# Rebalancing the top-k threshold search of the sparse-attention stage: rounds run before the attention loop, and the steps at which finished key masks are built

A Trainium2 kernel in raw Bass, reviewed for correctness before it was run.

## The reference

~~~python
import math
import jax, jax.numpy as jnp
from jax import lax
import numpy as np
D_MODEL = 1024
BATCH = 1
SEQ = 1024
DEPTH = 2
CHUNK = 64
N_MIXERS = 2
EPS = 1e-6
A_HEADS = 16
A_HEAD_DIM = 64
A_Q_RANK = 256
A_KV_RANK = 128
IDX_HEADS = 8
IDX_DIM = 64
TOPK_MAX = 256
Q_BLOCK = 128
A_PROJ = A_Q_RANK + A_KV_RANK + IDX_DIM + IDX_HEADS
B_HEAD = 64
B_HEADS = D_MODEL // B_HEAD
DECAY_RANK = 64
AAA_RANK = 64
GATE_RANK = 128
GN_EPS = 64e-5
D_FF = 2816
CONV_W = 3
N_A = (DEPTH + 1) // 2
N_B = DEPTH // 2
kernel_name = 'hybrid_dsa_rwkv7_convffn_adaln'
def rms_norm(x, g, eps=EPS):
    xf = x.astype(jnp.float32)
    y = xf * lax.rsqrt(jnp.mean(xf * xf, axis=-1, keepdims=True) + eps)
    return (y * g.astype(jnp.float32)).astype(x.dtype)
def layer_norm(x, g, b, eps=EPS):
    xf = x.astype(jnp.float32)
    mu = jnp.mean(xf, axis=-1, keepdims=True)
    var = jnp.mean(jnp.square(xf - mu), axis=-1, keepdims=True)
    y = (xf - mu) * lax.rsqrt(var + eps)
    return (y * g.astype(jnp.float32) + b.astype(jnp.float32)).astype(x.dtype)
def alibi_slopes(n):
    return jnp.power(2.0, -8.0 * jnp.arange(1, n + 1, dtype=jnp.float32) / n)
def dsa_mixer(h, w_in, q_norm, kv_norm, kidx_g, kidx_b, w_uq, w_qi, w_uk, w_uv, w_o):
    B, S, _ = h.shape
    proj = h @ w_in
    s1, s2, s3 = A_Q_RANK, A_Q_RANK + A_KV_RANK, A_Q_RANK + A_KV_RANK + IDX_DIM
    q_lat, c_kv, k_idx, w_idx = proj[..., :s1], proj[..., s1:s2], proj[..., s2:s3], proj[..., s3:]
    q_lat = rms_norm(q_lat, q_norm)
    c_kv = rms_norm(c_kv, kv_norm)
    k_idx = layer_norm(k_idx, kidx_g, kidx_b)
    q = (q_lat @ w_uq).reshape(B, S, A_HEADS, A_HEAD_DIM)
    q_abs = jnp.einsum('bshd,hcd->bshc', q, w_uk) * (A_HEAD_DIM ** -0.5)
    q_idx = (q_lat @ w_qi).reshape(B, S, IDX_HEADS, IDX_DIM)
    w_idx = w_idx * (IDX_HEADS ** -0.5 * IDX_DIM ** -0.5)
    k_top = min(TOPK_MAX, S // 4)
    key_chunk = jnp.arange(S) // CHUNK
    slopes = alibi_slopes(A_HEADS)
    nb = S // Q_BLOCK
    def to_blocks(t):
        return t.reshape(B, nb, Q_BLOCK, *t.shape[2:]).swapaxes(0, 1)
    def block(args):
        qa, qi, wi, start = args
        qpos = start + jnp.arange(Q_BLOCK)
        qchunk = qpos // CHUNK
        rel = jax.nn.relu(jnp.einsum('bqhd,bsd->bqhs', qi, k_idx))
        score = jnp.einsum('bqh,bqhs->bqs', wi, rel).astype(jnp.float32)
        admissible = key_chunk[None, :] <= qchunk[:, None]
        score = jnp.where(admissible[None], score, -jnp.inf)
        _, idx = lax.top_k(score, k_top)
        ckv_sel = jax.vmap(lambda cb, ib: cb[ib])(c_kv, idx)
        valid = (idx // CHUNK) <= qchunk[None, :, None]
        dist = jnp.abs(qpos[None, :, None] - idx).astype(jnp.float32)
        logits = jnp.einsum('bqhc,bqkc->bqhk', qa, ckv_sel).astype(jnp.float32)
        logits = logits - slopes[None, None, :, None] * dist[:, :, None, :]
        logits = jnp.where(valid[:, :, None, :], logits, -jnp.inf)
        p = jax.nn.softmax(logits, axis=-1).astype(ckv_sel.dtype)
        return jnp.einsum('bqhk,bqkc->bqhc', p, ckv_sel)
    starts = jnp.arange(nb) * Q_BLOCK
    o_lat = lax.map(block, (to_blocks(q_abs), to_blocks(q_idx), to_blocks(w_idx), starts))
    o_lat = o_lat.swapaxes(0, 1).reshape(B, S, A_HEADS, A_KV_RANK)
    o = jnp.einsum('bshc,hcd->bshd', o_lat, w_uv).reshape(B, S, A_HEADS * A_HEAD_DIM)
    return o @ w_o
def rwkv7_mixer(h, mu, w_r, w_k, w_v, w_o, w0, w1, w2, a0, a1, a2, g1, g2,
                k_k, k_a, r_k, gn_g, gn_b):
    B, S, D = h.shape
    H, N = B_HEADS, B_HEAD
    f32 = jnp.float32
    h_prev = jnp.pad(h, ((0, 0), (1, 0), (0, 0)))[:, :-1]
    dx = h_prev - h
    xr, xw, xk, xv, xa, xg = h + dx * mu[:, None, None, :]
    r = xr @ w_r
    k = xk @ w_k
    v = xv @ w_v
    w_log = -jax.nn.softplus(-(w0 + jnp.tanh(xw @ w1) @ w2)) - 0.5
    decay = jnp.exp(-jnp.exp(w_log.astype(f32)))
    a = jax.nn.sigmoid(a0 + (xa @ a1) @ a2)
    g = jax.nn.sigmoid(xg @ g1) @ g2
    kk = (k * k_k).reshape(B, S, H, N).astype(f32)
    kk = kk / jnp.maximum(jnp.sqrt(jnp.sum(kk * kk, axis=-1, keepdims=True)), 1e-12)
    k = k * (1 + (a - 1) * k_a)
    def seq_major(t):
        return t.reshape(B, S, H, N).transpose(1, 0, 2, 3).astype(f32)
    xs = (seq_major(r), seq_major(decay), seq_major(k), seq_major(v),
          kk.transpose(1, 0, 2, 3), seq_major(a))
    def step(state, inp):
        r_t, w_t, k_t, v_t, kk_t, a_t = inp
        sa = jnp.einsum('bhvk,bhk->bhv', state, -kk_t)
        state = (state * w_t[:, :, None, :]
                 + sa[..., None] * (kk_t * a_t)[:, :, None, :]
                 + v_t[..., None] * k_t[:, :, None, :])
        y = jnp.einsum('bhvk,bhk->bhv', state, r_t)
        return state, y
    state0 = jnp.zeros((B, H, N, N), f32)
    _, y = lax.scan(step, state0, xs)
    y = y.transpose(1, 0, 2, 3)
    mu_y = jnp.mean(y, axis=-1, keepdims=True)
    var_y = jnp.mean(jnp.square(y - mu_y), axis=-1, keepdims=True)
    y = (y - mu_y) * lax.rsqrt(var_y + GN_EPS)
    y = y * gn_g.reshape(H, N).astype(f32) + gn_b.reshape(H, N).astype(f32)
    rh, kh, vh = (t.reshape(B, S, H, N).astype(f32) for t in (r, k, v))
    y = y + jnp.sum(rh * kh * r_k.astype(f32), axis=-1, keepdims=True) * vh
    y = y.reshape(B, S, D).astype(h.dtype) * g
    return y @ w_o
def conv_ffn(h, w_up, conv_w, conv_b, w_down):
    u = h @ w_up
    c2 = u.shape[-1]
    u = lax.conv_general_dilated(u, conv_w[:, None, :].astype(u.dtype), window_strides=(1,),
                                 padding=[(CONV_W - 1, 0)],
                                 dimension_numbers=('NWC', 'WIO', 'NWC'),
                                 feature_group_count=c2) + conv_b
    ug, uv = u[..., :D_FF], u[..., D_FF:]
    return (jax.nn.silu(ug) * uv) @ w_down
def setup_inputs(seed: int = 0) -> dict:
    key = jax.random.key(seed)
    ks = iter(jax.random.split(key, 48))
    f32 = jnp.float32
    D = D_MODEL
    H, dh, C = A_HEADS, A_HEAD_DIM, A_KV_RANK
    def nrm(shape, scale):
        return jax.random.normal(next(ks), shape, f32) * scale
    def gain(shape):
        return 1.0 + nrm(shape, 0.05)
    return {
        'x': nrm((BATCH, SEQ, D), 1.0),
        'c': nrm((BATCH, D), 1.0),
        'ada_w': nrm((DEPTH, D, 6 * D), 0.5 * D ** -0.5),
        'ada_b': nrm((DEPTH, 6 * D), 0.02),
        'norm_mix': gain((DEPTH, D)),
        'norm_ffn': gain((DEPTH, D)),
        'norm_final': gain((D,)),
        'a_w_in': nrm((N_A, D, A_PROJ), D ** -0.5),
        'a_q_norm': gain((N_A, A_Q_RANK)),
        'a_kv_norm': gain((N_A, C)),
        'a_kidx_g': gain((N_A, IDX_DIM)),
        'a_kidx_b': nrm((N_A, IDX_DIM), 0.02),
        'a_w_uq': nrm((N_A, A_Q_RANK, H * dh), A_Q_RANK ** -0.5),
        'a_w_qi': nrm((N_A, A_Q_RANK, IDX_HEADS * IDX_DIM), A_Q_RANK ** -0.5),
        'a_w_uk': nrm((N_A, H, C, dh), C ** -0.5),
        'a_w_uv': nrm((N_A, H, C, dh), C ** -0.5),
        'a_w_o': nrm((N_A, H * dh, D), (H * dh) ** -0.5),
        'b_mu': jax.random.uniform(next(ks), (N_B, 6, D), f32),
        'b_w_r': nrm((N_B, D, D), D ** -0.5),
        'b_w_k': nrm((N_B, D, D), D ** -0.5),
        'b_w_v': nrm((N_B, D, D), D ** -0.5),
        'b_w_o': nrm((N_B, D, D), D ** -0.5),
        'b_w0': nrm((N_B, D), 0.5),
        'b_w1': nrm((N_B, D, DECAY_RANK), D ** -0.5),
        'b_w2': nrm((N_B, DECAY_RANK, D), 0.5 * DECAY_RANK ** -0.5),
        'b_a0': nrm((N_B, D), 0.1),
        'b_a1': nrm((N_B, D, AAA_RANK), D ** -0.5),
        'b_a2': nrm((N_B, AAA_RANK, D), 0.5 * AAA_RANK ** -0.5),
        'b_g1': nrm((N_B, D, GATE_RANK), D ** -0.5),
        'b_g2': nrm((N_B, GATE_RANK, D), GATE_RANK ** -0.5),
        'b_k_k': 0.85 + nrm((N_B, D), 0.05),
        'b_k_a': gain((N_B, D)),
        'b_r_k': nrm((N_B, B_HEADS, B_HEAD), 0.1),
        'b_gn_g': gain((N_B, D)),
        'b_gn_b': nrm((N_B, D), 0.02),
        'f_w_up': nrm((DEPTH, D, 2 * D_FF), D ** -0.5),
        'f_conv_w': nrm((DEPTH, CONV_W, 2 * D_FF), 0.6),
        'f_conv_b': nrm((DEPTH, 2 * D_FF), 0.02),
        'f_w_down': nrm((DEPTH, D_FF, D), D_FF ** -0.5),
    }
def reference(x, c, ada_w, ada_b, norm_mix, norm_ffn, norm_final,
              a_w_in, a_q_norm, a_kv_norm, a_kidx_g, a_kidx_b, a_w_uq, a_w_qi, a_w_uk, a_w_uv, a_w_o,
              b_mu, b_w_r, b_w_k, b_w_v, b_w_o, b_w0, b_w1, b_w2, b_a0, b_a1, b_a2, b_g1, b_g2,
              b_k_k, b_k_a, b_r_k, b_gn_g, b_gn_b,
              f_w_up, f_conv_w, f_conv_b, f_w_down):
    h = x
    c_act = jax.nn.silu(c)
    for i in range(DEPTH):
        mod = (c_act @ ada_w[i] + ada_b[i])[:, None, :]
        sh_m, sc_m, g_m, sh_f, sc_f, g_f = jnp.split(mod, 6, axis=-1)
        hn = rms_norm(h, norm_mix[i]) * (1 + sc_m) + sh_m
        j = i // N_MIXERS
        if i % N_MIXERS == 0:
            y = dsa_mixer(hn, a_w_in[j], a_q_norm[j], a_kv_norm[j], a_kidx_g[j], a_kidx_b[j],
                          a_w_uq[j], a_w_qi[j], a_w_uk[j], a_w_uv[j], a_w_o[j])
        else:
            y = rwkv7_mixer(hn, b_mu[j], b_w_r[j], b_w_k[j], b_w_v[j], b_w_o[j],
                            b_w0[j], b_w1[j], b_w2[j], b_a0[j], b_a1[j], b_a2[j],
                            b_g1[j], b_g2[j], b_k_k[j], b_k_a[j], b_r_k[j], b_gn_g[j], b_gn_b[j])
        h = h + g_m * y
        hn = rms_norm(h, norm_ffn[i]) * (1 + sc_f) + sh_f
        h = h + g_f * conv_ffn(hn, f_w_up[i], f_conv_w[i], f_conv_b[i], f_w_down[i])
    return rms_norm(h, norm_final)
_drawn_inputs = setup_inputs
def setup_inputs(seed=0):
    import zlib
    import numpy as np
    out = dict(_drawn_inputs(seed))
    spreads = {}
    factors = {'a_q_norm': 2.908,
     'a_kv_norm': 6.264,
     'a_kidx_b': 5.265,
     'b_w1': 4.368,
     'b_w2': 4.084,
     'b_a0': 5.909,
     'b_k_k': 200.0,
     'b_k_a': 5.175,
     'b_gn_g': 27.645,
     'b_gn_b': 38.073,
     'f_conv_b': 6.689,
     'norm_ffn': 4.375}
    for name, (base, spread) in spreads.items():
        noise = np.random.default_rng([zlib.crc32(name.encode()), seed]).standard_normal(out[name].shape)
        drawn = base * np.exp(spread * noise) if base else spread * noise
        out[name] = __import__('jax').numpy.asarray(drawn.astype(out[name].dtype))
    for name, factor in factors.items():
        out[name] = (out[name] * factor).astype(out[name].dtype)
    return out
~~~

## The kernel before

This version deadlocked:

~~~text
DeadlockException: Deadlock detected!
simulate(): machine quiescent with 24 timeline(s) still parked — deadlock:
  core 0 I-1043: parked on SemWait { wait: SyncWait { sync_type: semaphore, id: 105, ant_name: Some("w_used"), wait_mode: sem_ge_imm, wait_value: Some(7), wait_reg: None }, receive_overhead_ns: 35 }
  core 0 I-1045: parked on DeviceAcquire { device: Engine { engine: Pool, component: WAIT_STAGE }, role: OTHER, parts: DeviceParts { mask: 65535, mode: 0 } }
  core 0 I-1046: parked on DeviceAcquire { device: Engine { engine: Pool, component: WAIT_STAGE }, role: OTHER, parts: DeviceParts { mask: 65535, mode: 0 } }
  core 0 I-1048: parked on DeviceAcquire { device: Engine { engine: Pool, component: WAIT_STAGE }, role: OTHER, parts: DeviceParts { mask: 65535, mode: 0 } }
  core 0 I-1050: parked on DeviceAcquire { device: Engine { engine: Pool, component: WAIT_STAGE }, role: OTHER, parts: DeviceParts { mask: 65535, mode: 0 } }
  core 0 I-178: parked on SemWait { wait: SyncWait { sync_type: semaphore, id: 104, ant_name: Some("w_split"), wait_mode: sem_ge_imm, wait_value: Some(9), wait_reg: None }, receive_overhead_ns: 0 }
  core 0 I-18874: parked on DeviceAcquire { device: Engine { engine: Activation, component: WAIT_STAGE }, role: OTHER, parts: DeviceParts { mask: 65535, mode: 0 } }
  core 0 I-18874: parked on SemWait { wait: SyncWait { sync_type: semaphore, id: 188, ant_name: Some("d_x_min"), wait_mode: sem_ge_imm, wait_value: Some(33), wait_reg: None }, receive_overhead_ns: 8 }
[cut]
~~~

Parts that the change does not touch are left out, as marked.

~~~python
from collections import namedtuple
from contextlib import ExitStack
import concourse.bass as bass
from concourse import mybir
F32 = mybir.dt.float32
F32R = mybir.dt.float32r
U8 = mybir.dt.uint8
I32 = mybir.dt.int32
I16 = mybir.dt.int16
BF16 = mybir.dt.bfloat16
ACT = mybir.ActivationFunctionType
ALU = mybir.AluOpType
AX_X = mybir.AxisListType.X
P = 128
S = 1024
D = 1024
KT = D // P
TT = S // P
HALF = 512
NH = S // HALF
PAIRS = KT
CHUNK = 64
EPS = 1e-6
GN_EPS = 64e-5
A_HEADS, A_DH = 16, 64
Q_RANK, KV_RANK = 256, 128
IDX_HEADS, IDX_DIM = 8, 64
TOPK = 256
A_PROJ = Q_RANK + KV_RANK + IDX_DIM + IDX_HEADS
D_FF = 2816
FT = D_FF // P
CONV_W = 3
FF_TILES = 2
PARTS = FT // FF_TILES
UNSELECTED = 1e30
INADMISSIBLE = -2e38
TAKEN = -3e38
PARAM_ROWS = [
# ... lines 39 to 56 left out
PCOL, PTILES, NPCOL = param_columns()
class Kern:
    pass
def alloc(k, stack):
    nc = k.nc
    k.sb = lambda name, shape, dt=F32: stack.enter_context(nc.sbuf_tensor(name, shape, dt))
    k.sem = lambda name: stack.enter_context(nc.semaphore(name))
# ... lines 64 to 70 left out
    k.ps = [stack.enter_context(nc.psum_tensor(f"ps{i}", [P, S], F32)) for i in range(4)]
# ... lines 72 to 174 left out
def setup_stage(k, a):
    nc = k.nc
    RING = 8
    sems, owned = ExitStack(), []
    def sem(name):
        owned.append(sems.enter_context(nc.semaphore(name)))
        return owned[-1]
    with ExitStack() as st:
        sb = lambda name, shape, dt=F32: st.enter_context(nc.sbuf_tensor(name, shape, dt))
# ... lines 184 to 372 left out
def norm_stage(k, gain, layer=None, which=None, hi=None, lo=None, plain=None, keep=None, t=None):
# ... lines 374 to 385 left out
    with ExitStack() as own:
        st = keep or own
        t = t or [st.enter_context(k.nc.sbuf_tensor(f"nm_t{n}_{i}", [P, S], F32)) for i in range(2)] if modulated else None
        small = st.enter_context(k.nc.sbuf_tensor(f"nm_small{n}", [P, 3, TT], F32))
# ... lines 390 to 447 left out
def ffn_stage(k, a, layer):
# ... lines 449 to 453 left out
    with ExitStack() as st:
        sb = lambda name, shape, dt=F32: st.enter_context(nc.sbuf_tensor(f"{name}_{layer}", shape, dt))
# ... lines 456 to 482 left out
    UPS = 2 * FF_TILES
    STEP = UPS + KT
# ... lines 485 to 582 left out
    def pe_part(pe):
# ... lines 584 to 587 left out
        with pe.Fori(0, PARTS // 2) as i:
            for q in range(2):
                T, O = i * (2 * FF_TILES) + (tiles0 + q * FF_TILES), i * (2 * KT) + (outs0 + q * KT)
# ... lines 591 to 723 left out
def dsa_stage(k, a):
    nc = k.nc
    perm, early, scratch = ExitStack(), ExitStack(), ExitStack()
    sb = lambda st, name, shape, dt=F32: st.enter_context(nc.sbuf_tensor("d_" + name, shape, dt))
    before = 3 * k.stages
    spill = nc.dram_tensor("dsa_h", (KT, P, S), F32, kind="Internal").ap()
# ... lines 730 to 783 left out
    sem = {n: sems.enter_context(nc.semaphore("d_" + n)) for n in (
# ... lines 785 to 792 left out
    m_landed = [sems.enter_context(nc.semaphore(f"d_m_landed{i}")) for i in range(3)]
# ... lines 794 to 807 left out
    BATCHES = ((2, 3, 4, 5), (6, 7))
    BITS = 32
    SIGNED = (5,)
    COMMON = 20
    SEARCHES = (((2, 3, 4), 5, 0, BITS), ((6, 7), None, 0, COMMON), ((6,), None, COMMON, BITS), ((7,), None, COMMON, BITS))
# ... lines 813 to 816 left out
    def signs_at(i, r):
        return r if i == 0 else BITS
    def flips_at(i, r):
        return step_of(i, r) + signs_at(i, r)
# ... lines 821 to 951 left out
    NP = TT * PAIRS
    GROUPS = NP // 4
# ... lines 954 to 1028 left out
    AHEAD = len(U1)
# ... lines 1030 to 1075 left out
                else:
                    for t in range(2):
                        last = pe.matmul(out[:, cols], w_uq[:, t, m * P:(m + 1) * P], q_lat[:, t, cols],
                                         start=t == 0, stop=t == 1)
            last.then_inc(sem["pre_ps"], 1)
        pe.wait_ge(sem["relu1"], 2 * n)
        for m in range(4):
            for t in range(2):
                last = pe.matmul(bank(m)[:, 0:2 * P], w_qi[:, t, m * P:(m + 1) * P], q_lat[:, t, 6 * P:8 * P],
                                 start=t == 0, stop=t == 1)
            last.then_inc(sem["qi_ps"], 1)
        for A in range(NP + 2):
            if A == 0:
                pe.wait_ge(sem["qi_sb"], 8)
            if A < NP:
                qk_pe(pe, A)
            if 0 <= A - 1 < NP:
                transposes_pe(pe, A - 1)
            if A >= 2:
                values_pe(pe, A - 2)
            if A % 4 == 0 and A:
                sums_pe(pe, A // 4 - 1)
            if A < 4 * NU2:
                index2_pe(pe, A)
            if 0 <= A - 1 < 4 * NU2:
                weigh2_pe(pe, A - 1)
    def transposes_act(act, A):
        for e in range(2):
            for j in range(chunks(A)):
                c, t0, t1 = chunk0(A, e) + j, 4 * j, min(4 * j + 4, blocks(A))
                act.wait_ge(sem["t_ps"], c + 1)
                if A >= 2:
                    act.wait_ge(sem["pv"], A - 1)
                act.activation(p_t[A % 2][e][:, t0:t1, :].rearrange("p t q -> p (t q)"),
                               bank(4 + c % 2)[:, 0:(t1 - t0) * P], ACT.Copy).then_inc(sem["t_sb"], 1)
    def sums_act(act, g):
        c = sum_chunk(g)
        act.wait_ge(sem["t_ps"], c + 1)
        if g:
            act.wait_ge(sem["o_sb"], g)
        act.activation(rbc, bank(4 + c % 2), ACT.Copy).then_inc(sem["t_sb"], 1)
    def exp_act(act, A):
        n = keys(A // PAIRS)
        for e in range(2):
            h = 2 * (A % PAIRS) + e
            act.wait_ge(sem["x_min"], 2 * A + e + 1)
            act.activation(x[A % 2][e][:, 0:n], x[A % 2][e][:, 0:n], ACT.Exp, bias=small[:, 0, h:h + 1], scale=-1.0,
                           accum_out=small[:, 1, h:h + 1]).then_inc(sem["x_exp"], 1)
    def act_attention(act):
        act.wait_ge(sem["iota"], 1)
        act.activation(edge[:, :], edge[:, :], ACT.Abs).then_inc(sem["edge"], 1)
        for m in range(4):
            act.wait_ge(sem["qi_ps"], m + 1)
            act.activation(qi1[:, m, :], bank(m), ACT.Copy).then_inc(sem["qi_sb"], 1)
        r = 0
        for s, c0, c1 in U1:
            for j in range(IDX_HEADS):
                n, e = r // 2, r % 2
                act.wait_ge(sem["x1_ps"], n + 1)
                if r >= 2:
                    act.wait_ge(sem["acc1"], r - 1)
                act.activation(rel1[e][:, 0:c1 - c0], bank(2 * (n % 2) + e)[:, 0:c1 - c0], ACT.Relu
                               ).then_inc(sem["relu1"], 1)
                r += 1
                if r % 8 == 2 and r > 8:
                    key_act(act, r // 8 - 1)
        key_act(act, AHEAD - 1)
        for o in range(AHEAD, 3 * PAIRS):
            m, src = o % PAIRS, k.ps[2 + o % 2]
            act.wait_ge(sem["pre_ps"], o + 1)
            if o == PAIRS:
                act.wait_ge(sem["spilled"], 16 * KT)
            if o < PAIRS:
                act.activation(k_t[:, m, :], src[:, :], ACT.Copy).then_inc(sem["pre_sb"], 1)
            elif o < 2 * PAIRS:
                act.activation(v[:, m, :], src[:, :], ACT.Copy).then_inc(sem["pre_sb"], 1)
            else:
                if o == 2 * PAIRS:
                    act.wait_ge(sem["scale"], A_HEADS)
                act.activation(o_t[:, m, :], src[:, :], ACT.Copy, scale=q_scale[:, m:m + 1]).then_inc(sem["pre_sb"], 1)
            for i in range(EARLY):
                if min(AHEAD + 4 * i // 3 + 1, 3 * PAIRS - 1) == o:
                    sign_act(act, 0, i)
        for m in range(4):
            act.wait_ge(sem["qi_ps"], 8)
            act.activation(qi2[m], bank(m)[:, 0:2 * P], ACT.Copy).then_inc(sem["qi_sb"], 1)
        for A in range(NP + 2):
            if 0 <= A - 1 < NP:
                transposes_act(act, A - 1)
            if A < BITS - EARLY:
                sign_act(act, 0, EARLY + A)
            if A < NP:
                exp_act(act, A)
            if A % 4 == 0 and A:
                sums_act(act, A // 4 - 1)
            if A < 4 * NU2:
                s, c0, c1 = U2[A // 4]
                for e in range(2):
                    act.wait_ge(sem["x2_ps"], A + 1)
                    if A >= 2:
                        act.wait_ge(sem["y_ps"], A - 1)
                    act.activation(rel2[A % 2][e][:, 0:c1 - c0], bank(1 + 2 * e)[:, 0:c1 - c0], ACT.Relu
                                   ).then_inc(sem["relu2"], 1)
            if 4 <= A <= 4 * NU2 and A % 4 == 0:
                s, c0, c1 = U2[A // 4 - 1]
                act.wait_ge(sem["y_ps"], A)
                act.activation(dist_of(s, c0, c1), bank(7)[:, 0:c1 - c0], ACT.Copy).then_inc(sem["y_sb"], 1)
        act.wait_ge(sem["pv"], NP)
        for m in range(KT):
            act.dma_start(k.h[:, m, :], spill[m, :, :]).then_inc(h_back[m], 16)
    def search_begin(dve, b):
        if b:
            dve.wait_ge(sem["y_sb"], NU2)
        else:
            dve.wait_ge(sem["acc1"], IDX_HEADS * len(U1))
        for s in BATCHES[b]:
            dve.memset(dist_of(s)[0:CHUNK, keys(s) - CHUNK:keys(s)], INADMISSIBLE).then_inc(sem["init"], 1)
        if b == 0:
            dve.memset(cand[:, :], 0).then_inc(sem["init"], 1)
    def searched(eng, i, r):
        if r:
            eng.wait_ge(sem["cand"], step_of(i, r))
        else:
            eng.wait_ge(sem["init"], (5, 7)[i])
    def sign_act(act, i, r):
        s = SEARCHES[i][1]
        searched(act, i, r)
        act.activation(signs[:, 0:keys(s)], dist_of(s), ACT.Sign, bias=word_of(s).bitcast(F32), scale=-1.0,
                       accum_out=count[:, s - 2:s - 1]).then_inc(sem["sign"], 1)
    def look(dve, i, r):
        searched(dve, i, r)
        for j, s in enumerate(SEARCHES[i][0]):
            n = counts_at(i, r) + j
            if n >= 2:
                dve.wait_ge(sem["count"], n - 1)
            dve.tensor_scalar(junk[n % 2][:, 0:keys(s)], dist_of(s), word_of(s).bitcast(F32), None, ALU.is_ge, ALU.add,
                              accum_out=count[:, s - 2:s - 1]).then_inc(sem["count"], 1)
    def settle(dve, i, r):
        own, signed, first, last = SEARCHES[i]
        cols = slice(own[0] - 2, own[-1] - 1)
        bit = float(1 << (BITS - 1 - r)) if r else -1.0
        dve.wait_ge(sem["count"], counts_at(i, r) + len(own))
        dve.tensor_scalar(flip[:, cols], count[:, cols], TOPK - 0.5, bit, ALU.is_lt, ALU.mult).then_inc(sem["flip"], 1)
        if signed is not None:
            one = slice(signed - 2, signed - 1)
            dve.wait_ge(sem["sign"], signs_at(i, r) + 1)
            dve.tensor_scalar(flip[:, one], count[:, one], keys(signed) - 2 * TOPK + 1.5, bit, ALU.is_gt, ALU.mult
                              ).then_inc(sem["flip"], 1)
            cols = slice(min(cols.start, one.start), max(cols.stop, one.stop))
        dve.wait_ge(sem["flip"], flips_at(i, r) + (1 if signed is None else 2))
        dve.scalar_tensor_tensor(out=cand[:, cols], in0=flip[:, cols], scalar=(1 << (BITS - 1 - r)) >> 1, in1=cand[:, cols],
                                 op0=ALU.bitwise_xor, op1=ALU.bitwise_xor).then_inc(sem["cand"], 1)
    def above_dve(dve, s, n):
        dve.tensor_scalar(junk[0][:, 0:keys(s)], dist_of(s), word_of(s).bitcast(F32), None, ALU.is_gt, ALU.add,
                          accum_out=above[:, s - 2:s - 1]).then_inc(sem["above"], 1)
        dve.wait_ge(sem["above"], n)
    def next_word(dve, s):
        n0 = 10 * SIGNED.index(s)
        w, key = lambda c: word[:, c:c + 1], word_of(s)
        dve.tensor_scalar(tied[:, :], above[:, s - 2:s - 1], TOPK - 0.5, None, ALU.is_ge).then_inc(sem["next"], 1)
        dve.tensor_scalar(w(0), key, BITS - 1, 1, ALU.arith_shift_right, ALU.bitwise_or).then_inc(sem["next"], 1)
        dve.tensor_scalar(w(1), key, 65535, None, ALU.bitwise_and).then_inc(sem["next"], 1)
        dve.tensor_scalar(w(2), key, 16, None, ALU.arith_shift_right).then_inc(sem["next"], 1)
        dve.wait_ge(sem["next"], n0 + 4)
        dve.tensor_tensor(w(3), w(1), w(0), ALU.add).then_inc(sem["next"], 1)
        dve.wait_ge(sem["next"], n0 + 5)
        dve.tensor_scalar(w(4), w(3), 16, None, ALU.arith_shift_right).then_inc(sem["next"], 1)
        dve.wait_ge(sem["next"], n0 + 6)
        dve.tensor_tensor(w(5), w(2), w(4), ALU.add).then_inc(sem["next"], 1)
        dve.wait_ge(sem["next"], n0 + 7)
        dve.tensor_scalar(w(0), w(5), 16, None, ALU.logical_shift_left).then_inc(sem["next"], 1)
        dve.wait_ge(sem["next"], n0 + 8)
        dve.scalar_tensor_tensor(out=w(1), in0=w(3), scalar=65535, in1=w(0), op0=ALU.bitwise_and, op1=ALU.bitwise_or
                                 ).then_inc(sem["next"], 1)
        dve.wait_ge(sem["next"], n0 + 9)
        dve.copy_predicated(key, tied[:, :], w(1)).then_inc(sem["next"], 1)
    def search_end(dve, s):
        m, n, d, kth = s - 2, keys(s), dist_of(s), word_of(s).bitcast(F32)
        aboves = m + sum(s > t for t in SIGNED)
        dve.wait_ge(sem["cand"], step_of({6: 2, 7: 3}.get(s, 0), BITS))
        if m:
            dve.wait_ge(sem["masked"], m)
        above_dve(dve, s, aboves + 1)
        if s in SIGNED:
            next_word(dve, s)
            dve.wait_ge(sem["next"], 10 * SIGNED.index(s) + 10)
            above_dve(dve, s, aboves + 2)
        dve.tensor_scalar(equal[:, 0:n], d, kth, None, ALU.is_equal).then_inc(sem["equal"], 1)
        dve.wait_ge(sem["equal"], m + 1)
        dve.tensor_tensor_scan(rank[:, 0:n], equal[:, 0:n], equal[:, 0:n], above[:, m:m + 1], ALU.add, ALU.max
                               ).then_inc(sem["rank"], 1)
        dve.wait_ge(sem["rank"], m + 1)
        dve.scalar_tensor_tensor(out=equal[:, 0:n], in0=rank[:, 0:n], scalar=float(TOPK), in1=equal[:, 0:n],
                                 op0=ALU.is_gt, op1=ALU.mult).then_inc(sem["beyond"], 1)
        dve.wait_ge(sem["beyond"], m + 1)
        dve.scalar_tensor_tensor(out=equal[:, 0:n], in0=d, scalar=kth, in1=equal[:, 0:n],
                                 op0=ALU.is_lt, op1=ALU.add).then_inc(sem["below"], 1)
        dve.wait_ge(sem["below"], m + 1)
        dve.scalar_tensor_tensor(out=d, in0=equal[:, 0:n], scalar=UNSELECTED, in1=edge_of(s),
                                 op0=ALU.mult, op1=ALU.add).then_inc(sem["masked"], 1)
    EARLY = 16
    SECOND, ALONE, LAST = 2 * PAIRS + 1, 2 * PAIRS + 1 + COMMON, 6 * PAIRS
    def round_with(A):
        if A < BITS - EARLY:
            return 0, EARLY + A
        if SECOND <= A < ALONE:
            return 1, A - SECOND
        return None
    def rounds_alone(A):
        if ALONE <= A < LAST - 2:
            at = lambda n: COMMON + (BITS - COMMON) * (n - ALONE) // (LAST - 2 - ALONE)
            return 2, range(at(A), at(A + 1))
        if LAST <= A < LAST + 6:
            at = lambda n: COMMON + (BITS - COMMON) * (n - LAST) // 6
            return 3, range(at(A), at(A + 1))
        return 2, range(0)
    def masked_in(A):
        return {BITS - EARLY: (2, 3), 17: (4,), 18: (5,), LAST - 2: (6,), LAST + 6: (7,)}.get(A, ())
    def dve_attention(dve):
        dve.wait_ge(sem["edge"], 1)
        for s in range(2):
            dve.tensor_copy(dist_of(s), edge_of(s)).then_inc(sem["near"], 1)
            dve.wait_ge(sem["near"], 2 * s + 1)
            dve.memset(dist_of(s)[0:CHUNK, keys(s) - CHUNK:keys(s)], UNSELECTED).then_inc(sem["near"], 1)
        r = 0
        for s, c0, c1 in U1:
            for j in range(IDX_HEADS):
                dve.wait_ge(sem["relu1"], r + 1)
                part, col = dist_of(s, c0, c1), wi[:, s, j:j + 1]
                if j == 0:
                    dve.tensor_scalar(part, rel1[0][:, 0:c1 - c0], col, None, ALU.mult).then_inc(sem["acc1"], 1)
                else:
                    dve.wait_ge(sem["acc1"], r)
                    dve.scalar_tensor_tensor(out=part, in0=rel1[j % 2][:, 0:c1 - c0], scalar=col, in1=part,
                                             op0=ALU.mult, op1=ALU.add).then_inc(sem["acc1"], 1)
                r += 1
        search_begin(dve, 0)
        for i in range(EARLY):
            look(dve, 0, i)
            settle(dve, 0, i)
        def scale_out(g):
            s, m0 = g // 2, 4 * (g % 2)
            dve.wait_ge(sem["t_sb"], sum_chunk(g) + 1)
            dve.wait_ge(sem["pv"], 4 * g + 4)
            dve.tensor_tensor(o_t[:, m0:m0 + 4, s * P:(s + 1) * P], bank(6).rearrange("p (m q) -> p m q", q=P),
                              rbc.rearrange("p (m q) -> p m q", q=P), ALU.mult).then_inc(sem["o_sb"], 1)
        def sums_dve(g):
            h = 8 * (g % 2)
            dve.wait_ge(sem["x_exp"], 8 * g + 8)
            dve.reciprocal(small[:, 2, h:h + 8], small[:, 1, h:h + 8]).then_inc(sem["rsum"], 1)
        for A in range(NP):
            s = A // PAIRS
            n = keys(s)
            if A and round_with(A - 1) is not None:
                settle(dve, *round_with(A - 1))
            if A % 4 == 2 and A > 4:
                scale_out(A // 4 - 1)
            dve.wait_ge(sem["qk_ps"], A + 1)
            if A == 0:
                dve.wait_ge(sem["near"], 4)
            if A >= 2:
                dve.wait_ge(sem["t_ps"], chunks_end(A - 2))
            if s >= 2:
                dve.wait_ge(sem["masked"], s - 1)
            for e in range(2):
                h = 2 * (A % PAIRS) + e
                dve.tensor_tensor_reduce(x[A % 2][e][:, 0:n], k.ps[e][:, 0:n], dist_of(s), slope(h), -TAKEN,
                                         ALU.add, ALU.min, small[:, 0, h:h + 1]).then_inc(sem["x_min"], 1)
            if A % 4 == 0 and A:
                sums_dve(A // 4 - 1)
            if A == SECOND:
                search_begin(dve, 1)
            if round_with(A) is not None:
                look(dve, *round_with(A))
            i, alone = rounds_alone(A)
            for r in alone:
                look(dve, i, r)
                settle(dve, i, r)
            for m in masked_in(A):
                search_end(dve, m)
        sums_dve(GROUPS - 1)
        scale_out(GROUPS - 1)
    def pool_attention(pool):
        pool.wait_ge(k.stage_done, prep_done)
        pool.iota(edge[:, :], [[-1, S]], base=S - P, channel_multiplier=1, allow_small_or_imprecise_dtypes=True
                  ).then_inc(sem["iota"], 1)
        for i, s in enumerate(BATCHES[1]):
            if i:
                pool.wait_ge(sem["y_ps"], 8)
            for j in range(IDX_HEADS):
                pool.tensor_scalar(diag[:, j, :], k.ident[:, :], wi[:, s, j:j + 1], 1.0, ALU.mult, ALU.mult
                                   ).then_inc(sem["diag"], 1)
    k.parts["pool"].append(pool_attention)
    k.parts["pe"].append(pe_attention)
    k.parts["act"].append(act_attention)
    k.parts["dve"].append(dve_attention)
    stage_end(k)
    def clear(dve):
        for s in list(sem.values()) + m_landed:
            dve.sem_clear(s)
    k.parts["dve"].append(clear)
    late_mods(k, a, r1, lat, 1, lambda dve, m: dve.wait_ge(h_back[m], 16), o_t, o_hi, o_lo)
    stage_end(k)
    sems.close()
def late_mods(k, a, room, nsq, w0, ready, x, x_hi, x_lo):
    ROWS, COUNT, PER = 6, (4 - w0) * KT, 4
    w_o = a.a_w_o[0].rearrange("(k p) n -> p k n", p=P)
    landed = [k.sem(f"dm_landed{i}") for i in range(ROWS)]
    acc_done, summed, done, resid = (k.sem("dm_" + n) for n in ("acc", "sum", "done", "resid"))
    rows = [room[:, i * D:(i + 1) * D] for i in range(ROWS)]
    acc = [room[:, (ROWS + i) * D:(ROWS + i + 1) * D] for i in range(2)]
    front = NormFront(k, [nsq[:, 0:S], nsq[:, S:2 * S]], k.ps[3][:, HALF:HALF + TT], nsq[:, 2 * S:3 * S])
    b0 = stream_loop(k, None, [(lambda i, m=m: w_o[:, :, m * P:(m + 1) * P], KT) for m in range(KT)])
    def load(act, n):
        if n >= ROWS:
            act.wait_ge(acc_done, n - ROWS + 1)
        w, kt = w0 + n // KT, n % KT
        act.dma_start(rows[n % ROWS], a.ada_w[0, kt * P:(kt + 1) * P, (2 + w) * D:(3 + w) * D]).then_inc(landed[n % ROWS], 16)
    def act_first(act):
        for n in range(ROWS):
            load(act, n)
    def act_rest(act):
        for m in range(KT):
            act.wait_ge(resid, m + 1)
            front.act(act, m)
            for n in range(PER * m, PER * (m + 1)):
                if n + ROWS < COUNT:
                    load(act, n + ROWS)
    def pe_mod(pe, w):
        pe.wait_ge(acc_done, KT * (w + 1))
        for m in range(KT):
            last = pe.matmul(k.ps[3][:, KT * w + m:KT * w + m + 1], acc[w % 2][:, m * P:(m + 1) * P], k.ones[:, 0:1],
                             start=True, stop=True)
        last.then_inc(summed, 1)
    def pe_part(pe):
        for m in range(KT):
            if m >= 3:
                pe.wait_ge(resid, m - 2)
            for kt in range(KT):
                wait_split(k, pe, b0 + m, kt)
                if m == 0:
                    pe.wait_ge(x_ready, kt + 1)
                for n in range(NH):
                    cols = slice(n * HALF, (n + 1) * HALF)
                    last = passes3(pe, k.ps[m % 3][:, cols], k.w_hi[m % 2][:, kt, :], k.w_lo[m % 2][:, kt, :],
                                   x_hi[:, kt, cols], x_lo[:, kt, cols], kt == 0, kt == KT - 1)
            last.then_inc(k.w_used, 1)
            if m >= 3 and m % 2 == 1:
                pe_mod(pe, m // 2 - 1)
        front.pe_end(pe)
    def dve_row(dve, n):
        w, kt = n // KT, n % KT
        dve.wait_ge(landed[n % ROWS], 16 * (n // ROWS) + 16)
        if kt == 0:
            if w >= 2:
                dve.wait_ge(summed, w - 1)
            dve.tensor_scalar(acc[w % 2], rows[n % ROWS], k.cact[:, 0:1], None, ALU.mult).then_inc(acc_done, 1)
        else:
            dve.wait_ge(acc_done, n)
            dve.scalar_tensor_tensor(out=acc[w % 2], in0=rows[n % ROWS], scalar=k.cact[:, kt:kt + 1], in1=acc[w % 2],
                                     op0=ALU.mult, op1=ALU.add).then_inc(acc_done, 1)
    def dve_part(dve):
        for m in range(KT):
            block_done(k, dve, b0 + m)
            ready(dve, m)
            gate = mod_col(0, 2, m)
            dve.scalar_tensor_tensor(out=k.h[:, m, :], in0=k.ps[m % 3][:, :], scalar=k.mod[:, gate:gate + 1],
                                     in1=k.h[:, m, :], op0=ALU.mult, op1=ALU.add).then_inc(resid, 1)
            for n in range(PER * m, min(PER * (m + 1), COUNT)):
                dve_row(dve, n)
            front.dve(dve, m)
        c = (2 + w0) * KT
        n = COUNT
        dve.wait_ge(summed, COUNT // KT)
        dve.tensor_tensor(k.mod[:, c:c + n], k.ps[3][:, 0:n], k.pc[:, PCOL["ada_b"] + c:PCOL["ada_b"] + c + n], ALU.add
                          ).then_inc(done, 1)
    k.parts["act"].append(act_first)
    x_ready = split_tiles(k, "d_o", x, x_hi, x_lo)
    k.parts["act"].append(act_rest)
    k.parts["pe"].append(pe_part)
    k.parts["dve"].append(dve_part)
DECAY_C = 0.6065306597126334
R_, K_, V_, W_, A_, G_ = range(6)
def rwkv_project(k, a, scr, pool_const, pieces):
    nc = k.nc
    st = ExitStack()
    sb = lambda name, shape, dt=F32: st.enter_context(nc.sbuf_tensor("rp_" + name, shape, dt))
    sem = {n: k.sem("rp_" + n) for n in ("const", "t", "x", "hi", "lo", "hid", "w2", "half", "free", "sec", "ev")}
    RING = 4
    stored = [k.sem(f"rp_stored{i}") for i in range(2)]
    before = 3 * k.stages
    hn = sb("hn", [P, KT, S + 1])
    x_hi, x_lo = sb("x_hi", [P, KT, S + 1], F32R), sb("x_lo", [P, KT, S + 1], F32R)
    omu = sb("omu", [P, 48])
    wa2 = sb("wa2", [P, D])
    g2 = sb("g2", [P, D])
    wa_h = sb("wa_h", [P, S])
    g_h = sb("g_h", [P, S])
    x = [sb(f"x{i}", [P, S]) for i in range(3)]
    stage = [sb(f"stage{i}", [P, S]) for i in range(RING)]
    lo0 = norm_stage(k, PCOL["norm_mix"] + KT, 1, 0, hi=x_hi[:, :, 1:S + 1], lo=x_lo[:, :, 1:S + 1],
                     plain=lambda kt: hn[:, kt, 1:S + 1], t=x)
    st.close()
    hn_done = k.norm_hi
    NPAIR = 2 + 3 * (KT // 2)
    b0, landed0, hi_done0 = k.blocks, list(k.landed), 2 * k.blocks + k.hi_extra
    k.hi_extra += 12
    k.blocks += 2 * NPAIR
    k.landed[0] += 32 + 16 * (NPAIR - 2)
    k.landed[1] += 16 + 16 * (NPAIR - 2)
    R0, K0, V0 = 2, 2 + KT // 2, 2 + KT
    MIX = (0, 2, 3)
    SECONDS = KT + KT // 2
    v = lambda w: w[0].rearrange("(k p) n -> p k n", p=P)
    def halves(n):
        return slice(n * (KT // 2), (n + 1) * (KT // 2))
    def sp_part(sp):
        sp.wait_ge(k.w_split, b0 + 1)
# ... lines 1494 to 1750 left out
def rwkv_stage(k, a):
    nc = k.nc
    scr = nc.dram_tensor("rwkv_scratch", (6, PAIRS, P, S), F32, kind="Internal").ap()
    yscr = nc.dram_tensor("rwkv_y", (PAIRS, P, S), F32, kind="Internal").ap()
    st = consts = ExitStack()
    sb = lambda name, shape, dt=F32: st.enter_context(nc.sbuf_tensor("rc_" + name, shape, dt))
# ... lines 1757 to 1770 left out
    CONST_PIECES = 9
# ... lines 1772 to 1824 left out
    BLK = S // P
    LV = range(1, 6)
    STEPS = 2 * BLK
    UPD = STEPS - 2
    T_A, T_B, T_K, G_M, G_BR, G_KA, G_KR = range(7)
# ... lines 1830 to 1858 left out
    y_t = st.enter_context(nc.sbuf_tensor("rc_y_t", [P, KT, S], F32))
    y_hi = st.enter_context(nc.sbuf_tensor("rc_y_hi", [P, KT, S], F32R))
    y_lo = st.enter_context(nc.sbuf_tensor("rc_y_lo", [P, KT, S], F32R))
    nsq = st.enter_context(nc.sbuf_tensor("rc_nsq", [P, 3, S], F32))
# ... lines 1863 to 2109 left out
    REMOVED, KEYS = 1, 0
# ... lines 2111 to 2218 left out
    TB, KS = (2, 3, 4, 5), (0, 1, 4, 5)
# ... lines 2220 to 2526 left out
def out_stage(k, a):
    nc = k.nc
    RING = 4
    with ExitStack() as st:
        y = st.enter_context(nc.sbuf_tensor("y", [P, KT, S], F32))
        row = [st.enter_context(nc.sbuf_tensor(f"out_row{i}", [P, D], F32)) for i in range(RING)]
# ... lines 2533 to 2602 left out
_INS = ['x', 'c', 'ada_w', 'ada_b', 'norm_mix', 'norm_ffn', 'norm_final',
# ... lines 2604 to 2607 left out
def kernel(**inputs):
# ... lines 2609 to 2614 left out
    for name in _INS:
        v = _np.ascontiguousarray(inputs[name])
        arrays[f"in_{name}_dram"] = v
        views[name] = nc.dram_tensor(f"in_{name}_dram", v.shape, _mybir.dt.from_np(v.dtype), kind="ExternalInput").ap()
    views["out"] = nc.dram_tensor("out_0_dram", (1, S, D), F32, kind="ExternalOutput").ap()
# ... lines 2620 to 2623 left out
~~~

## The change

The top-k threshold of query blocks 2 to 5 is found by a 32-round bitwise search shared by the Vector and Scalar engines. Some rounds run ahead of the attention loop and the rest run one per loop step. The change runs 17 rounds ahead instead of 16, so the last round settles at step 15 and the masks of blocks 2 and 3 are ready before step 16 first needs one. The masks of blocks 4 and 5 move one step earlier, to steps 16 and 17.

~~~diff
--- before.py
+++ after.py
@@ -1272,9 +1272,9 @@
                                  op0=ALU.is_lt, op1=ALU.add).then_inc(sem["below"], 1)
         dve.wait_ge(sem["below"], m + 1)
         dve.scalar_tensor_tensor(out=d, in0=equal[:, 0:n], scalar=UNSELECTED, in1=edge_of(s),
                                  op0=ALU.mult, op1=ALU.add).then_inc(sem["masked"], 1)
-    EARLY = 16
+    EARLY = 17
     SECOND, ALONE, LAST = 2 * PAIRS + 1, 2 * PAIRS + 1 + COMMON, 6 * PAIRS
     def round_with(A):
         if A < BITS - EARLY:
             return 0, EARLY + A
@@ -1289,9 +1289,9 @@
             at = lambda n: COMMON + (BITS - COMMON) * (n - LAST) // 6
             return 3, range(at(A), at(A + 1))
         return 2, range(0)
     def masked_in(A):
-        return {BITS - EARLY: (2, 3), 17: (4,), 18: (5,), LAST - 2: (6,), LAST + 6: (7,)}.get(A, ())
+        return {BITS - EARLY: (2, 3), 16: (4,), 17: (5,), LAST - 2: (6,), LAST + 6: (7,)}.get(A, ())
     def dve_attention(dve):
         dve.wait_ge(sem["edge"], 1)
         for s in range(2):
             dve.tensor_copy(dist_of(s), edge_of(s)).then_inc(sem["near"], 1)
~~~

## The check

The check is the build for the chip, then a run in the instruction-level simulator with its race detector on. The run must end, and the outputs must be finite and agree with the reference within bounds. The ways it can end:

A. it passes
B. a data race: two accesses to the same memory (SBUF, PSUM or DRAM) that nothing orders, a PSUM bank conflict among them
C. a semaphore race: a wait that different increments can meet, or an increment or clear that is not ordered with a wait and can change what the wait sees
D. deadlock or hang: instructions wait on each other for ever, whether the build finds the cycle, the simulator stops, or the run times out
E. NaN or inf turns up in an output or on the way
F. wrong values: finite, but they differ from the reference by more than the check allows
G. a read of memory that was never written or still holds another tile's data, or an access out of bounds
H. the build refuses the kernel: no space, an operand or instruction that the hardware rules do not allow, or a check of the builder such as low-precision accumulation
I. the chip stops the program with an error

## The review, before the run

**Old deadlock.** With `EARLY = 16`, `masked_in` built masks 2 and 3 at the end of step 16. Step 16 itself begins with `dve.wait_ge(sem["masked"], s - 1)`, where s = 2, so the Vector engine waited on itself. ACT's park on `d_x_min` ≥ 33 (A = 16, e = 0) fits. Now `BITS - EARLY` is 15:
- `round_with(14)` gives round 31, which settles at the start of step 15.
- `search_end(2)` and `search_end(3)` follow at the end of step 15, so `masked` is 2 before step 16.
- Later needs are met: block 4 at A = 32, 5 at 40, 6 at 48 (built at 46), 7 at 56 (built at 54).

**ACT sign rounds.** Rounds 0–16 run in the `o` loop, and the `min(..., 3 * PAIRS - 1)` clamp puts late rounds, including 16, at o = 23 in order. Rounds 17–31 run at A = 0..14. `sign_act(0, 17 + A)` needs `cand` from `settle(0, 16 + A)`, which is the early loop for A = 0 and the start of step A afterwards. That settle needs the sign of ACT's previous step. There is no cycle, and increments total 32.

**Second search.** `SECOND` is 17. `y_sb` reaches NU2 at ACT step 16 if blocks 6 and 7 give four pieces. That depends on PE's `weigh2_pe(15)` and `sums_pe(3)`, and `sums_dve(3)` at A = 16 precedes it. No cycle appears. `round_with(15)` and `round_with(16)` are None, so no settle is repeated or lost.

**Mask construction.** The `above` count for block 5 is 3+1, then 3+2, and `aboves` adds one for later blocks. The `next` sequence waits at each dependent step. `equal` and `rank` reuse is guarded by `masked` ≥ m. Columns of `cand`, `count` and `flip` for blocks 6 and 7 are disjoint from block 5's.

**PSUM.** At A < 16 scores use at most 256 columns, so banks 0 and 2. The indexer uses banks 1 and 3, and its sum uses bank 7. The change does not alter this.

**Numerics.** The same 32 rounds run on the same data.

**Least trusted place: `junk[0]` at step 17.** The order there is `search_begin(dve, 1)`, `look(1, 0)`, then `search_end(5)`.
- The first search makes 3 × 32 = 96 counts, so block 6's look has n = 96 and writes `junk[0][:, 0:896]`. Block 7's has n = 97 and writes `junk[1]`, after waiting only for `count` ≥ 96, which covers n = 0..95.
- `search_end(5)` waits for `cand` ≥ `step_of(0, BITS)` and `masked` ≥ 3. Both were met before these looks were issued.
- `above_dve` then writes `junk[0][:, 0:768]` with no wait on `count` ≥ 97.

Nothing orders the write of n = 96 before this one except the Vector queue. Inside `look`, the same distance-two overwrite of `junk[n % 2]` is guarded by `dve.wait_ge(sem["count"], n - 1)`. The `near` and `acc1` waits before memsets guard same-engine overwrites too. The Trainium skill's VectorE page says the pipeline drain is no visibility fence between consecutive Vector instructions, though its measurements are of reads.

The other mask builds escape this. At 15, 46 and 54 the `cand` wait implies that all earlier looks were counted, and step 16 has no look. The old version had the same overlap at steps 17 and 18, but it stopped at 16, so its run says nothing about this spot. The visible waits suggest that the detector wants a semaphore here. If it accepts in-order Vector writes, the version should pass.

Chances: A 39%, B 46%, C 2%, D 6%, E 1%, F 3%, G 1%, H 1%, I 1%.

Forecast: B

## The result

The version failed with a data race.

~~~text
RaceCondition: Single-core race (core 0)
WRITE(d_junk0) without proper synchronization with prior op WRITE(d_junk0) which is DVE instruction #438, but this WRITE is only synchronized with DVE instructions through #437.
Prior Instruction I-22399 : DVE TensorScalarPtr wait:S[d_count]>=95 out=[dt.uint8@d_junk0_set:[[1024, 128], [1, 896]], dt.float32@d_count_set+4:[[6, 128], [1, 1]]] in=[dt.float32@d_dist_set+2688:[[4608, 128], [1, 896]], dt.float32@d_cand_set+4:[[6, 128], [1, 1]]] op0=AluOpType.is_ge reverse0=False op1=AluOpType.add reverse1=False apply_transpose=False is_tensor_scalar_addr=False is_scalar_tensor_tensor=False is_tensor_tensor_scan=False negate_second_output=False  update:S[d_count]++1
Current Instruction I-22404 : DVE TensorScalarPtr wait:S[d_masked]>=3 out=[dt.uint8@d_junk0_set:[[1024, 128], [1, 768]], dt.float32@d_above_set+3:[[6, 128], [1, 1]]] in=[dt.float32@d_dist_set+1920:[[4608, 128], [1, 768]], dt.float32@d_cand_set+3:[[6, 128], [1, 1]]] op0=AluOpType.is_gt reverse0=False op1=AluOpType.add reverse1=False apply_transpose=False is_tensor_scalar_addr=False is_scalar_tensor_tensor=False is_tensor_tensor_scan=False negate_second_output=False  update:S[d_above]++1
~~~

## The repair

A later version passed the same check. Against the failing version:

~~~diff
--- before.py
+++ after.py
@@ -1337,28 +1337,28 @@
                 dve.wait_ge(sem["t_ps"], chunks_end(A - 2))
             if s >= 2:
                 dve.wait_ge(sem["masked"], s - 1)
             for e in range(2):
                 h = 2 * (A % PAIRS) + e
                 dve.tensor_tensor_reduce(x[A % 2][e][:, 0:n], k.ps[e][:, 0:n], dist_of(s), slope(h), -TAKEN,
                                          ALU.add, ALU.min, small[:, 0, h:h + 1]).then_inc(sem["x_min"], 1)
             if A % 4 == 0 and A:
                 sums_dve(A // 4 - 1)
+            for m in masked_in(A):
+                search_end(dve, m)
             if A == SECOND:
                 search_begin(dve, 1)
             if round_with(A) is not None:
                 look(dve, *round_with(A))
             i, alone = rounds_alone(A)
             for r in alone:
                 look(dve, i, r)
                 settle(dve, i, r)
-            for m in masked_in(A):
-                search_end(dve, m)
         sums_dve(GROUPS - 1)
         scale_out(GROUPS - 1)
     def pool_attention(pool):
         pool.wait_ge(k.stage_done, prep_done)
         pool.iota(edge[:, :], [[-1, S]], base=S - P, channel_multiplier=1, allow_small_or_imprecise_dtypes=True
                   ).then_inc(sem["iota"], 1)
         for i, s in enumerate(BATCHES[1]):
             if i:
                 pool.wait_ge(sem["y_ps"], 8)
~~~

## Which parts matter

Each of these was run through the same check:

- only the part of the repair at lines 1346 to 1346 (from `if A == SECOND:`) of the failing version: failed with a data race ("RaceCondition: Single-core race (core 0) / WRITE(d_lat) without proper synchronization with prior op READ(d_lat) which is DVE instruction #420, but this WRITE is only synchronized with DVE instructions through #419. / Prior Instruction I-22368 : DVE TensorScalarPtr wait:S[d_below]>=2 out=[dt.float32@d_dist_set+768:[[4608, 128], [1, 512]]] in=[dt.bfloat16@d_lat_set+4096:[[6144, 128], [1, 512]], 1000000000000000000000000000000, dt.float32@d_edge_set+512:[[1024, 128], [1, 512]]] op0=AluOpType.mult reverse0=False op1=AluOpType.add reverse1=False apply_transp")
- only the part of the repair at lines 1354 to 1355 (from `for m in masked_in(A):`) of the failing version: deadlocked ("DeadlockException: Deadlock detected! / simulate(): machine quiescent with 18 timeline(s) still parked — deadlock: /   core 0 I-1043: parked on SemWait { wait: SyncWait { sync_type: semaphore, id: 105, ant_name: Some("w_used"), wait_mode: sem_ge_imm, wait_value: Some(7), wait_reg: None }, receive_overhead_ns: 35 }")

## Why

The fault is the place of the mask-building loop within a step. In the failing version, step A = `SECOND` = 17 ran `search_begin(dve, 1)`, then `look(dve, 1, 0)`, then `search_end(dve, 5)`, because `masked_in` now held `17: (5,)`. The scratch tensor `junk[0]` is written by both of the last two.

**The first write.** Search 0 counts three blocks in each of 32 rounds, which gives 96 counts, n = 0 to 95. The first look of search 1 therefore has n = 96 for block 6 and writes `junk[n % 2]`, that is `junk[0][:, 0:896]`. Before it stands `dve.wait_ge(sem["count"], n - 1)`, a wait for 95. The tool prints exactly this as the prior instruction: `wait:S[d_count]>=95`, width 896, written to `d_junk0`. Block 7 follows with n = 97 in `junk[1]`, after a wait for `count` ≥ 96. That covers n = 0 to 95 only.

**The second write.** `search_end(dve, 5)` has m = 3. It waits for the last `cand` of search 0 and for `masked` ≥ 3. Both were met before either look was issued, so neither says anything about n = 96. `above_dve` then writes `junk[0][:, 0:768]`. This is the current instruction, with `wait:S[d_masked]>=3`, width 768 and the block-5 column of `above`.

The look was DVE instruction #438, and the later write was ordered only through #437. That fits the look's own wait for `init` ≥ 7, which would make #437 the memset of block 7. The numbering is not printed far enough to prove it.

**The repair.** The two lines move from the end of the step to just after `sums_dve`. At step 17, `search_end(5)` now comes first:
- Its writes to `junk[0]` follow the settle of round 31, which waited for all 96 counts.
- Each `above_dve` ends with `dve.wait_ge(sem["above"], n)`, so the look with n = 96 issues only after those writes are confirmed.

This restores a real order and does not hide the conflict. At steps 15, 16, 46 and 54 the same loop runs with no look in the step, so only step 17 gains from the move.

**The parts.** Both halves of the move are needed, and the diff has no unrelated lines.
- Removing only the old loop deadlocked. Step 16 waits at `dve.wait_ge(sem["masked"], s - 1)`, and the only printed increment of `masked` is in `search_end`, which no printed line calls any more. The lines of the message shown do not name that wait; this follows from the code.
- Adding only the new loop leaves both loops, so every `search_end` runs twice in its step. The race it reports is a different one, on `d_lat`. Its prior instruction, with `wait:S[d_below]>=2` and width 512, is the last write of block 3's mask. A repeat of `search_end(2)` would overwrite `equal` with every wait already met, which explains the message if `equal` lies in `d_lat`. That run does not test the new position by itself.

The runs do not show whether a wait for `count` ≥ 97 before `above_dve` at step 17 would also pass (not run).

## On a chip

Nothing shown says that this does harm on a chip. Both writes come from one Vector queue into scratch that no printed line reads, and the counts go to separate `accum_out` columns. The Trainium skill's VectorE page warns that the drain is no visibility fence between consecutive Vector instructions, but its measurements are of reads after writes, not of two writes.

## The review in hindsight

The review was right, in letter and in place. The deciding step was to set the order inside step 17, `search_begin`, `look(1, 0)`, `search_end(5)`, beside the count 3 × 32 = 96. It then asked what each wait in `search_end(5)` covers: "Both were met before these looks were issued." The tool's prior and current instructions are the two it named, with widths 896 and 768.

It also saw why the other steps escape, and that the earlier version's deadlock at step 16 kept the same overlap from being reached. Its one reservation, whether the detector accepts in-order Vector writes, was weighed from the waits that already guard same-engine overwrites, the distance-two wait inside `look` among them, and was left open. That left A at 39% against B at 46%; the run settles it. No real flaw shows in the steps that led to the forecast.

## What to carry to other kernels

When a change removes a deadlock, check the code after the old stopping point as if it had never run, because the earlier result says nothing about it; check work that moves to another step afresh as well. For every scratch tensor that two routines share, list the writes in queue order at the exact step and ask which semaphore value confirms the previous write; a wait that was met before that write was issued does not order anything after it. In this check, these two Vector writes to the same scratch needed an order by semaphore even though no printed line reads the bytes.
